# Reworked RMS-norm statistics and row broadcast, early PSUM seeding of the first parked MLP group, and prefetched loads in the output projection

A Trainium2 kernel in Tile, reviewed for correctness before it was run.

## The reference

~~~python
import math
import jax, jax.numpy as jnp
from jax import lax
import numpy as np
D_MODEL = 1024
BATCH = 1
SEQ = 1024
DEPTH = 2
CHUNK = 64
MEM_LEN = 256
N_MIXERS = 2
N_A = (DEPTH + 1) // 2
N_B = DEPTH // 2
D_LRU = D_MODEL // 2
LRU_BLOCKS = 8
LRU_BLK = D_LRU // LRU_BLOCKS
CONV_WIDTH = 4
LRU_C = 8.0
FOX_HEADS = 8
FOX_HD = 64
FOX_WIDTH = FOX_HEADS * FOX_HD
Q_BLOCK = 128
XA_HEADS = 4
XA_HD = 128
XA_WIDTH = XA_HEADS * XA_HD
D_FF = 4 * D_MODEL
EPS = 1e-6
NEG_INF = -1e30
kernel_name = "hybrid_rglru_fox_memxattn_trunk"
def rms_norm(x, g):
    xf = x.astype(jnp.float32)
    y = xf * lax.rsqrt(jnp.mean(xf * xf, axis=-1, keepdims=True) + EPS)
    return (y * g.astype(jnp.float32)).astype(x.dtype)
def _lin_combine(left, right):
    a1, b1 = left
    a2, b2 = right
    return a1 * a2, a2 * b1 + b2
def rglru_group(h, w_in, conv_w, conv_b, w_r, b_r, w_i, b_i, lam):
    B, S, _ = h.shape
    proj = h @ w_in
    u, gate, xq = jnp.split(proj, [D_LRU, 2 * D_LRU], axis=-1)
    u = lax.conv_general_dilated(
        u, conv_w[:, None, :].astype(u.dtype), window_strides=(1,),
        padding=[(CONV_WIDTH - 1, 0)], dimension_numbers=("NWC", "WIO", "NWC"),
        feature_group_count=D_LRU) + conv_b
    ub = u.reshape(B, S, LRU_BLOCKS, LRU_BLK)
    r = jax.nn.sigmoid(jnp.einsum("bsnc,ncd->bsnd", ub, w_r).reshape(B, S, D_LRU) + b_r)
    i = jax.nn.sigmoid(jnp.einsum("bsnc,ncd->bsnd", ub, w_i).reshape(B, S, D_LRU) + b_i)
    log_a = -LRU_C * r.astype(jnp.float32) * jax.nn.softplus(-lam.astype(jnp.float32))
    a = jnp.exp(log_a)
    b = jnp.sqrt(-jnp.expm1(2.0 * log_a)) * (i.astype(jnp.float32) * u.astype(jnp.float32))
    _, hs = lax.associative_scan(_lin_combine, (a, b), axis=1)
    y = hs.astype(h.dtype) * jax.nn.gelu(gate, approximate=True)
    return y, xq
def fox_group(h, w_in, b_f, q_gain, k_gain):
    B, S, _ = h.shape
    n_qb = S // Q_BLOCK
    proj = h @ w_in
    q, k, v, f_logit, xq = jnp.split(
        proj, [FOX_WIDTH, 2 * FOX_WIDTH, 3 * FOX_WIDTH, 3 * FOX_WIDTH + FOX_HEADS], axis=-1)
    q = rms_norm(q.reshape(B, S, FOX_HEADS, FOX_HD), q_gain)
    k = rms_norm(k.reshape(B, S, FOX_HEADS, FOX_HD), k_gain)
    v = v.reshape(B, S, FOX_HEADS, FOX_HD)
    log_f = jax.nn.log_sigmoid(f_logit.astype(jnp.float32) + b_f.astype(jnp.float32))
    c = jnp.cumsum(log_f, axis=1).transpose(0, 2, 1)
    kh = k.transpose(0, 2, 1, 3)
    vh = v.transpose(0, 2, 1, 3)
    q_blocks = q.reshape(B, n_qb, Q_BLOCK, FOX_HEADS, FOX_HD).transpose(1, 0, 3, 2, 4)
    c_blocks = c.reshape(B, FOX_HEADS, n_qb, Q_BLOCK).transpose(2, 0, 1, 3)
    q_pos = jnp.arange(S, dtype=jnp.int32).reshape(n_qb, Q_BLOCK)
    k_pos = jnp.arange(S, dtype=jnp.int32)
    scale = 1.0 / math.sqrt(FOX_HD)
    def one_block(args):
        qb, cb, pos = args
        s = jnp.einsum("bhqd,bhkd->bhqk", qb, kh).astype(jnp.float32) * scale
        s = s + cb[..., :, None] - c[:, :, None, :]
        s = jnp.where(pos[:, None] >= k_pos[None, :], s, NEG_INF)
        p = jax.nn.softmax(s, axis=-1)
        return jnp.einsum("bhqk,bhkd->bhqd", p.astype(vh.dtype), vh)
    o = lax.map(one_block, (q_blocks, c_blocks, q_pos))
    o = o.transpose(1, 0, 3, 2, 4).reshape(B, S, FOX_WIDTH)
    return o, xq
def memory_group(xq, mem, g_mem, w_kv, q_gain, k_gain):
    B, S, _ = xq.shape
    M = mem.shape[1]
    kv = rms_norm(mem, g_mem) @ w_kv
    k, v = jnp.split(kv, [XA_WIDTH], axis=-1)
    q = rms_norm(xq.reshape(B, S, XA_HEADS, XA_HD), q_gain)
    k = rms_norm(k.reshape(B, M, XA_HEADS, XA_HD), k_gain)
    v = v.reshape(B, M, XA_HEADS, XA_HD)
    s = jnp.einsum("bshd,bmhd->bhsm", q, k).astype(jnp.float32) * (1.0 / math.sqrt(XA_HD))
    p = jax.nn.softmax(s, axis=-1)
    o = jnp.einsum("bhsm,bmhd->bshd", p.astype(v.dtype), v)
    return o.reshape(B, S, XA_WIDTH)
def sqrelu_mlp(h, w1, w2):
    return jnp.square(jax.nn.relu(h @ w1)) @ w2
def setup_inputs(seed: int = 0) -> dict:
    key = jax.random.key(seed)
    ks = jax.random.split(key, 32)
    f32 = jnp.float32
    def nrm(k, shape, fan_in):
        return jax.random.normal(k, shape, f32) * (fan_in ** -0.5)
    def gain(k, shape):
        return 1.0 + 0.05 * jax.random.normal(k, shape, f32)
    def small(k, shape):
        return 0.02 * jax.random.normal(k, shape, f32)
    x = jax.random.normal(ks[0], (BATCH, SEQ, D_MODEL), f32)
    mem = jax.random.normal(ks[1], (BATCH, MEM_LEN, D_MODEL), f32)
    a_c = jax.random.uniform(ks[2], (N_A, D_LRU), f32, 0.9, 0.999)
    s_lam = a_c ** (1.0 / LRU_C)
    lru_lambda = jnp.log(s_lam) - jnp.log1p(-s_lam)
    return {
        "x": x,
        "mem": mem,
        "norm_mix": gain(ks[3], (DEPTH, D_MODEL)),
        "norm_mem": gain(ks[4], (DEPTH, D_MODEL)),
        "w_mem_kv": nrm(ks[5], (DEPTH, D_MODEL, 2 * XA_WIDTH), D_MODEL),
        "xa_q_gain": gain(ks[6], (DEPTH, XA_HD)),
        "xa_k_gain": gain(ks[7], (DEPTH, XA_HD)),
        "w_out": nrm(ks[8], (DEPTH, D_LRU + XA_WIDTH, D_MODEL), D_LRU + XA_WIDTH),
        "norm_mlp": gain(ks[9], (DEPTH, D_MODEL)),
        "w_mlp_in": nrm(ks[10], (DEPTH, D_MODEL, D_FF), D_MODEL),
        "w_mlp_out": nrm(ks[11], (DEPTH, D_FF, D_MODEL), D_FF),
        "w_in_a": nrm(ks[12], (N_A, D_MODEL, 2 * D_LRU + XA_WIDTH), D_MODEL),
        "conv_w": nrm(ks[13], (N_A, CONV_WIDTH, D_LRU), CONV_WIDTH),
        "conv_b": small(ks[14], (N_A, D_LRU)),
        "w_rgate": nrm(ks[15], (N_A, LRU_BLOCKS, LRU_BLK, LRU_BLK), LRU_BLK),
        "b_rgate": small(ks[16], (N_A, D_LRU)),
        "w_igate": nrm(ks[17], (N_A, LRU_BLOCKS, LRU_BLK, LRU_BLK), LRU_BLK),
        "b_igate": small(ks[18], (N_A, D_LRU)),
        "lru_lambda": lru_lambda,
        "w_in_b": nrm(ks[19], (N_B, D_MODEL, 3 * FOX_WIDTH + FOX_HEADS + XA_WIDTH), D_MODEL),
        "b_forget": jax.random.uniform(ks[20], (N_B, FOX_HEADS), f32, 1.0, 6.0),
        "fox_q_gain": gain(ks[21], (N_B, FOX_HD)),
        "fox_k_gain": gain(ks[22], (N_B, FOX_HD)),
    }
def reference(x, mem, norm_mix, norm_mem, w_mem_kv, xa_q_gain, xa_k_gain, w_out,
              norm_mlp, w_mlp_in, w_mlp_out, w_in_a, conv_w, conv_b, w_rgate, b_rgate,
              w_igate, b_igate, lru_lambda, w_in_b, b_forget, fox_q_gain, fox_k_gain):
    for layer in range(DEPTH):
        h = rms_norm(x, norm_mix[layer])
        j = layer // N_MIXERS
        if layer % N_MIXERS == 0:
            y_mix, xq = rglru_group(h, w_in_a[j], conv_w[j], conv_b[j], w_rgate[j], b_rgate[j],
                                    w_igate[j], b_igate[j], lru_lambda[j])
        else:
            y_mix, xq = fox_group(h, w_in_b[j], b_forget[j], fox_q_gain[j], fox_k_gain[j])
        y_mem = memory_group(xq, mem, norm_mem[layer], w_mem_kv[layer],
                             xa_q_gain[layer], xa_k_gain[layer])
        x = x + jnp.concatenate([y_mix, y_mem], axis=-1) @ w_out[layer]
        x = x + sqrelu_mlp(rms_norm(x, norm_mlp[layer]), w_mlp_in[layer], w_mlp_out[layer])
    return x
_drawn_inputs = setup_inputs
def setup_inputs(seed=0):
    import zlib
    import numpy as np
    out = dict(_drawn_inputs(seed))
    spreads = {}
    factors = {'norm_mem': 8.0,
     'xa_q_gain': 8.0,
     'xa_k_gain': 8.0,
     'b_rgate': 34.062,
     'b_igate': 29.835,
     'fox_q_gain': 22.446,
     'fox_k_gain': 22.699}
    for name, (base, spread) in spreads.items():
        noise = np.random.default_rng([zlib.crc32(name.encode()), seed]).standard_normal(out[name].shape)
        drawn = base * np.exp(spread * noise) if base else spread * noise
        out[name] = __import__('jax').numpy.asarray(drawn.astype(out[name].dtype))
    for name, factor in factors.items():
        out[name] = (out[name] * factor).astype(out[name].dtype)
    return out
~~~

## The kernel before

This version passed the check below.

Parts that the change does not touch are left out, as marked.

~~~python
import math
from collections import deque
from contextlib import ExitStack
import concourse.bass as bass
import concourse.tile as tile
from concourse import mybir
from concourse.masks import make_identity
from concourse._compat import with_exitstack
F32 = mybir.dt.float32
F32R = mybir.dt.float32r
I32 = mybir.dt.int32
AF = mybir.ActivationFunctionType
ALU = mybir.AluOpType
AX = mybir.AxisListType
PSUM = bass.MemoryType.PSUM
DRAM = bass.MemoryType.DRAM
P = 128
S = 1024
D = 1024
H = 512
KD = 8
M = 256
DFF = 4096
EPS = 1e-6
# ... lines 25 to 27 left out
MAGIC = 12582912.0
BIG = 3.0e38
GELU_C = math.sqrt(2.0 / math.pi)
PCOLS = {}
# ... lines 32 to 41 left out
NPAR = _layout()
class Slots:
    def __init__(self, pool, dtype, free, held):
        self.pool, self.dtype, self.free_, self.held = pool, dtype, free, held
    def get(self):
# ... lines 47 to 50 left out
        t = self.pool.tile([P, H], self.dtype, tag=f"u{i}", bufs=1, name=f"{'f' if self.dtype == F32 else 'r'}{i}_{k}")
# ... lines 52 to 58 left out
    LATER = 100
class Unit:
    HOME = {"a11": "a11", "a12": "a12", "a22": "a22", "S3": "a11", "S4": "a12", "S1": "a21"}
    ALL = ("a11", "a12", "S2", "S3", "S1", "a22", "S4")
# ... lines 63 to 77 left out
stream = [0]
def drain(g):
    for _ in g:
        pass
def advance(g, n=1):
    live = True
    for _ in range(n):
# ... lines 85 to 100 left out
TUNE = {
# ... lines 102 to 128 left out
class Builder:
    NU = 86
    NRING = 3
    PB = {"pj": 2, "s": 2, "pt": 3, "o": 1}
    def __init__(self, ctx, tc, ins, out):
        self.tc, self.nc, self.ins, self.out = tc, tc.nc, ins, out
        nc = self.nc
        cst = ctx.enter_context(tc.tile_pool(name="cst", bufs=1))
        self.sm = ctx.enter_context(tc.tile_pool(name="sm", bufs=2))
        self.ps = ctx.enter_context(tc.tile_pool(name="ps", bufs=1, space=PSUM))
        self.dr = ctx.enter_context(tc.tile_pool(name="dr", bufs=1, space=DRAM))
        self.cst = cst
        up = ctx.enter_context(tc.tile_pool(name="up", bufs=1))
        free, held = deque((i, 0, 0) for i in range(self.NU)), []
        self.R = Slots(up, F32R, free, held)
        self.F = Slots(up, F32, free, held)
        self.wraw = [cst.tile([P, 1056], F32, name=f"wr{i}") for i in range(4)]
        self.ubuf = [self.wraw[3][:, i * 520:i * 520 + H + 3] for i in range(2)]
        self.whi = [cst.tile([P, 1056], F32R, name=f"wh{i}") for i in range(self.NRING)]
        self.wlo = [cst.tile([P, 1056], F32R, name=f"wl{i}") for i in range(self.NRING)]
        self.par = cst.tile([P, NPAR], F32, name="par")
        nc.sync.dma_start(self.par, ins["par"])
        self.ident = cst.tile([P, P], F32, name="ident")
        self.ones = cst.tile([P, P], F32, name="ones")
        nc.vector.memset(self.ones, 1.0)
        make_identity(nc, self.ident)
        self.cD = cst.tile([P, 1], F32, name="cD")
        nc.vector.memset(self.cD, 1.0 / D)
        self.conv = False
        self.grp = None
        self.grp_prev, self.grp_cur = [], []
        self.plan = []
        self.wpos = self.wload = self.wrawn = 0
        self.rs_tok = [None, None]
        self.vx = [None, None]
        self.rsb = [None, None]
        self.ss = [None, None]
        self.uid = 0
        self.done = set()
        self.parked = {}
        self.stp = {}
        self.tst = {}
        self.xres = {}
        self.xg = [None, None]
        self.ymix = [None, None]
        self.hs = [None, None]
        self.ymem = [None, None]
        self.xqs = [None, None]
        warm = self.psum("pt")
        for _ in range(18):
            nc.tensor.matmul(warm[:, :P], lhsT=self.ones, rhs=self.ones, start=True, stop=True)
    def nm(self, s):
        self.uid += 1
        return f"{s}_{self.uid}"
# ... lines 183 to 185 left out
    def psum(self, tag):
        return self.ps.tile([P, 512], F32, tag=tag, bufs=self.PB[tag], name=self.nm("ps" + tag))
    def small(self, n, tag, bufs=2):
        return self.sm.tile([P, n], F32, tag=tag, bufs=bufs, name=self.nm(tag))
    def after(self, later, earlier):
        self.tc.add_manual_dep(
# ... lines 192 to 207 left out
    def share(self):
        own, keep = {}, {}
        for j, e in enumerate(self.plan):
# ... lines 211 to 213 left out
            if k in own:
                if k not in keep:
                    keep[k] = [self.dr.tile([P, full], F32R, name=self.nm("wsp")) for _ in range(2)]
# ... lines 217 to 220 left out
        keep[k] = [self.dr.tile([P, 1024], F32R, name=self.nm("wsp")) for _ in range(2)]
# ... lines 222 to 253 left out
    HALF = 528
# ... lines 255 to 298 left out
    def _wunit(self, hi, lo, unit, what):
        V = self.nc.vector
# ... lines 301 to 319 left out
    def wpair(self):
# ... lines 321 to 323 left out
        return [self._wbuf(j) for j in (i, i + 1)]
    def mm(self, out, terms, behind=None):
        n = len(terms)
        for j, (a, b) in enumerate(terms):
# ... lines 328 to 337 left out
    def t3(ah, al, bh, bl):
        return [(ah, bh), (ah, bl), (al, bh)]
    def rsqrt(self, v, n, tag, bufs=2):
        nc = self.nc
        y = self.small(n, tag, bufs)
# ... lines 343 to 349 left out
    def log1p_exp_negabs(self, z, n, tag):
        nc = self.nc
        V = nc.vector
# ... lines 353 to 377 left out
        return e
    def sqacc(self, k, h, xt, behind=None):
        nc = self.nc
        sq = self.F.get()
        i = nc.scalar.activation(sq[:, :H], xt, AF.Square)
        if behind is not None:
            self.after(i, behind)
        if k == 0:
            self.ss[h] = sq
        else:
            nc.vector.tensor_tensor(self.ss[h][:, :H], self.ss[h][:, :H], sq[:, :H], ALU.add)
            self.F.put(sq)
    def sq_pe(self, m, h, xt, behind=None):
        sq = self.F.get()
        i = self.nc.scalar.activation(sq[:, :H], xt, AF.Square)
        if behind is not None:
            self.after(i, behind)
        if m == 0:
            self.stp[h] = [None, []]
        self.stp[h][1].append((m, sq))
        self.sq_mm(h, 4)
    def sq_mm(self, h, keep):
        if self.stp[h][0] is None:
            self.stp[h][0] = self.psum("o")
        st, todo = self.stp[h]
        while len(todo) > keep:
            m, sq = todo.pop(0)
            for t in range(4):
                self.nc.tensor.matmul(st[:, t:t + 1], lhsT=sq[:, t * P:(t + 1) * P], rhs=self.cD,
                                      start=(m == 0 and t == 0), stop=(m == 7), skip_group_check=True)
            self.F.put(sq)
    def tok_sums(self, src, n, tag, behind=None):
        nc = self.nc
        st = self.small(2 * n, tag, 1)
        xs = [self.F.get() for _ in range(2 * n)]
        for k, x in enumerate(xs):
            nc.sync.dma_start(x[:, :H], src[k // 2, :, k % 2 * H:(k % 2 + 1) * H])
        for t in range(n):
            for j in range(2):
                x = xs[2 * t + j]
                i = nc.scalar.activation(x[:, :H], x[:, :H], AF.Square, scale=1.0 / math.sqrt(D),
                                         accum_out=st[:, j * n + t:j * n + t + 1])
                if behind is not None:
                    self.after(i, behind)
        self.F.put(*xs)
        return st
    def tok_var(self, v, st, n):
        self.nc.vector.scalar_tensor_tensor(v, st[:, :n], EPS, st[:, n:], ALU.add, ALU.add)
    def split(self, xt, g, n=H, behind=None):
        hi, lo = self.R.get(), self.R.get()
        self.last_hi = self.nc.scalar.activation(hi[:, :n], xt, AF.Copy, scale=g)
        if behind is not None:
            self.after(self.last_hi, behind)
        self.nc.vector.scalar_tensor_tensor(lo[:, :n], xt, g, hi[:, :n].bitcast(F32), ALU.mult, ALU.subtract)
        return hi, lo
    def split_sb(self, src, n=H, behind=None):
        hi, lo = self.R.get(), self.R.get()
        i = self.nc.scalar.activation(hi[:, :n], src, AF.Copy)
        if behind is not None:
            self.after(i, behind)
        self.nc.vector.tensor_tensor(lo[:, :n], src, hi[:, :n].bitcast(F32), ALU.subtract)
        return hi, lo
    def norm_fin(self, h, bcast, behind=None):
        drain(self.norm_fin_g(h, bcast, behind))
    def norm_fin_g(self, h, bcast, behind=None):
        nc = self.nc
        ss = None
        if h in self.tst:
            pass
        elif h in self.stp:
            self.sq_mm(h, 0)
            st = self.stp.pop(h)[0]
        else:
            ss = self.ss[h]
            st = self.psum("o")
            for t in range(4):
                self.mm(st[:, t:t + 1], [(ss[:, t * P:(t + 1) * P], self.cD)], behind if t == 0 else None)
        self.vx[h] = self.small(4, f"vx{h}")
        if h in self.tst:
            self.tok_var(self.vx[h], self.tst.pop(h), 4)
        else:
            nc.vector.tensor_scalar(self.vx[h], st[:, :4], EPS, None, ALU.add)
        self.rs_tok[h] = self.rsqrt(self.vx[h], 4, f"rst{h}")
        if ss is not None:
            self.F.put(ss)
        if bcast:
            yield
            dg = self.F.get()
            for t in range(4):
                nc.gpsimd.tensor_scalar(dg[:, t * P:(t + 1) * P], self.ident, self.rs_tok[h][:, t:t + 1], 0.0, ALU.mult, ALU.add)
            pb = self.psum("o")
            self.mm(pb, [(self.ones, dg[:, :H])])
            self.rsb[h] = dg
            nc.scalar.activation(dg[:, :H], pb, AF.Copy)
    def load_x(self, k, h, src):
        x = self.F.get()
        self.nc.sync.dma_start(x[:, :H], src[k, :, h * H:(h + 1) * H])
        return x
    def norm_split(self, h, g, src, stats):
        xs = self.xg[h] = []
        ahead = deque()
        for k in range(8):
            while k + len(ahead) < min(8, k + 4):
                ahead.append(self.load_x(k + len(ahead), h, src))
            x = ahead.popleft()
            if stats:
                self.sqacc(k, h, x[:, :H])
            xs.append(self.split(x[:, :H], self.pc(g, k)))
            self.F.put(x)
# ... lines 487 to 510 left out
    def xg_free(self, h):
        for hi, lo in self.xg[h]:
            self.R.put(hi, lo)
    def tok_proj(self, xs, t, ws, n, tag="pj"):
        ps = self.psum(tag)
        c = slice(t * P, (t + 1) * P)
# ... lines 517 to 522 left out
        return ps
    def raw_stats(self, ps, raw, st, hd, dve):
        nc = self.nc
        if dve:
# ... lines 527 to 529 left out
        if st is not None:
            self.raw_sums(raw, st, hd, M)
    def raw_sums(self, raw, st, hd, n):
        nc = self.nc
        sq = self.F.get()
# ... lines 535 to 637 left out
    def xattn(self, h):
# ... lines 639 to 673 left out
        def values(pr):
            pend = None
            o = None
            def pv(hd, mt, ph, pl, o):
                vh, vl = self.vM[mt]
                c = slice(hd * P, (hd + 1) * P)
# ... lines 680 to 711 left out
    def plan_mv(self, name, idx=range(4)):
        for i in idx:
            self.plan.append(self.ent(name, i, 1024, 2))
    def proj_T(self, xs, tag="pj"):
        wh, wl = self.wnext()
        ps = self.psum(tag)
# ... lines 718 to 723 left out
    def lru_init(self):
        nc = self.nc
        self.halo = [self.cst.tile([P, 3], F32, name=f"halo{m}") for m in range(4)]
        self.hsl = [self.cst.tile([P, 1], F32, name=f"hsl{m}") for m in range(4)]
        for m in range(4):
            nc.vector.memset(self.halo[m], 0.0)
    def lru_setup(self):
        nc = self.nc
        lam = self.pc("lam", 0, 4)
        L = self.log1p_exp_negabs(lam, 4, "spl")
# ... lines 734 to 736 left out
        self.sp4 = self.cst.tile([P, 4], F32, name="sp4")
        self.sp8 = self.cst.tile([P, 4], F32, name="sp8")
# ... lines 739 to 772 left out
    def lru_gate(self, h, m, ps):
        nc = self.nc
        g, t = self.F.get(), self.F.get()
        G, T = g[:, :H], t[:, :H]
# ... lines 777 to 783 left out
    def lru_scan(self, h, ri):
        nc = self.nc
        V = nc.vector
# ... lines 787 to 807 left out
        for m in range(4):
            r, i = ri[m]
            inv = r0s[m]
            V.tensor_tensor(r[:, n], r[:, n], inv[:, n], ALU.mult)
            nc.gpsimd.tensor_scalar(inv[:, n], inv[:, n], -2.0, -1.0, ALU.mult, ALU.add)
            V.scalar_tensor_tensor(i[:, n], i[:, n], -1.0, r[:, n], ALU.mult, ALU.mult)
            V.tensor_tensor_scan(r[:, n], inv[:, n], i[:, n], 0.0 if h == 0 else self.hsl[m], ALU.mult, ALU.add)
# ... lines 815 to 828 left out
    def outproj_tail(self, k):
        t = [[self.R.get() for _ in range(2)] for _ in range(2)]
        for a, d in zip(t, self.keep[k]):
            for j in range(2):
                self.nc.gpsimd.dma_start(a[j], d[:, j * H:(j + 1) * H])
        return t
    def outproj(self, h, ks, src, dst, gain, last, banks=("pj",), tail=None):
        nc = self.nc
        per = 8 // len(ks)
        for m in range(8):
            x = self.load_x(m, h, src)
            if tail is not None and m > 5:
                wh, wl = (a[m - 6] for a in tail)
            elif m % per == 0:
                wh, wl = self.wnext()
            ps = self.psum(banks[m % len(banks)])
            terms = []
            for i, k in enumerate(ks):
                i += m % per * len(ks) if tail is None or m < 6 else 0
                c = slice(i * P, (i + 1) * P)
                terms += self.t3(wh[:, c], wl[:, c], *(self.ymix[h][k] if k < 4 else self.ymem[h][k - 4]))
            yield from self.mmq(ps, terms, 6)
            xv = x[:, :H]
            nc.vector.tensor_tensor(xv, xv, ps, ALU.add)
            if last:
                self.sqacc(m, h, xv) if gain is None else self.sq_pe(m, h, xv)
            if dst is not None:
                nc.sync.dma_start(dst[m, :, h * H:(h + 1) * H], xv)
            if last and gain is not None:
                self.xquad(gain, m, x)
            else:
                self.F.put(x)
            yield
        for k in ks:
            self.R.put(*(self.ymix[h][k] if k < 4 else self.ymem[h][k - 4]))
        for a in tail or ():
            self.R.put(*a)
    def outproj2(self, h, k0, k1, src, gain, side):
        nc = self.nc
        tags = ["pj", "pj", "s", "s", "pt", "pt", "pt"]
        n = len(tags)
        pss = []
        def terms(ks, ws):
# ... lines 872 to 876 left out
        def part(ps, ks, first, last):
            ts = terms(ks, self.wnext())
            for j, (a, b) in enumerate(ts):
                nc.tensor.matmul(ps, lhsT=a, rhs=b, start=(first and j == 0), stop=(last and j == len(ts) - 1))
                if j == 5:
                    yield
        for m in range(n):
            pss.append(self.psum(tags[m]))
            yield from part(pss[m], k0, True, False)
            advance(side, 2)
            yield
        drain(side)
        for m in range(8):
            x = self.load_x(m, h, src)
            if m == n:
                pss.append(self.psum("pj"))
                yield from part(pss[m], k0, True, False)
            yield from part(pss[m], k1, False, True)
            xv = x[:, :H]
            nc.vector.tensor_tensor(xv, xv, pss[m], ALU.add)
            self.sq_pe(m, h, xv)
            nc.sync.dma_start(self.xs[m, :, h * H:(h + 1) * H], xv)
            self.xquad(gain, m, x)
            yield
        for k in k0 + k1:
            self.R.put(*(self.ymix[h][k] if k < 4 else self.ymem[h][k - 4]))
    def kv_gw_free(self):
        self.kv_free()
        for a, b in self.gw:
            self.R.put(a, b)
        yield
    def xquad(self, gain, m, x):
        nc = self.nc
        V = nc.vector
        n = slice(0, H)
        if m % 2 == 0:
            if m == 0:
                self.tp = {k: [None] * 4 for k in ("t1", "t2", "t3", "t4", "b22")}
                self.later = {k: [] for k in ("t3", "t1", "t4", "b22")}
            self.x12 = x, self.load_x(m, 0, self.xs)
            return
        q = m // 2
        x12, x11 = self.x12
        x21, x22 = self.load_x(m, 0, self.xs), x
        ga, gb = self.pc(gain, m - 1), self.pc(gain, m)
        V.tensor_tensor(x11[:, n], x12[:, n], x11[:, n], ALU.subtract)
        nc.scalar.activation(x11[:, n], x11[:, n], AF.Copy, scale=ga)
        t2, t3 = self.F.get(), self.F.get()
        V.scalar_tensor_tensor(t2[:, n], x22[:, n], gb, x11[:, n], ALU.mult, ALU.subtract)
# ... lines 926 to 937 left out
    def plan_unit(self, name, i, names=Unit.ALL):
# ... lines 939 to 941 left out
        return u
    def plan_mlp(self, l, parked, wait):
        for g in wait:
            self.plan_unit("w1", 8 * l + g, Unit.ALL[1:2])
        for g in range(8):
            self.plan_unit("w1", 8 * l + g, Unit.ALL[2:] if g in parked + wait else Unit.ALL)
            self.plan_unit("w2", 8 * l + g)
    def product(self, banks, parts, start, done=None):
# ... lines 950 to 974 left out
    def mlp_park(self, g, pause=False):
# ... lines 976 to 982 left out
        def done(o, ps):
# ... lines 984 to 986 left out
            kept.append(c)
        yield from self.product([self.psum("pj") for _ in range(2)], b21, True, done)
        kept = t + kept
        if g:
            d = self.dr.tile([4, P, H], F32, name=self.nm("park"))
            for i, f in enumerate(kept):
                self.nc.sync.dma_start(d[i], f[:, n])
            self.F.put(*kept)
            self.parked[g] = d
        else:
            self.parked[g] = kept
    def mlp_back(self, g):
        if g in self.parked:
            d = self.parked[g]
            self.parked[g] = [self.F.get() for _ in range(4)]
            for i, f in enumerate(self.parked[g]):
                self.nc.sync.dma_start(f[:, :H], d[i])
    def mlp_z(self, l, g, hook):
        nc = self.nc
        V = nc.vector
        n = slice(0, H)
        xp = dict(self.tp, b11=self.xg[0][0::2], b21=self.xg[0][1::2])
        A = [self.psum("pt") for _ in range(2)]
        hz = self.hz = [dict() for _ in range(2)]
        hp = self.hp = {}
        def run(banks, key, start, done):
            hook(key)
            yield from self.product(banks, xp[key], start, done)
            if g == 7:
                for a, b in xp[key]:
                    self.R.put(a, b)
        def c11(o, ps):
            self.plus(hz[o]["b11"], ps)
            self.relu2(hz[o]["b11"], hz[o]["b11"][:, n], 0)
        t, t2, w = [], [], []
        if g in self.parked:
            t = self.parked.pop(g)
            for o in range(2):
                hz[o]["b11"] = t[2 + o]
            t = t[:2]
            for o in range(2):
                if g:
                    nc.scalar.activation(A[o], t[o][:, n], AF.Copy)
                else:
                    nc.tensor.matmul(A[o], lhsT=self.ident, rhs=t[o][:, n], start=True, stop=True)
            self.F.put(*t)
            yield
        else:
            yield from run(A, "b11", True, self.copies(t))
            for o in range(2):
                hz[o]["b11"] = t[o]
            yield from run([self.psum("pj") for _ in range(2)], "b21", True, c11)
        yield from run(A, "t2", False, self.copies(t2))
        C = [self.psum("s") for _ in range(2)]
# ... lines 1041 to 1073 left out
    def mlp_out(self, l, g, mid, side=None):
        nc = self.nc
        V = nc.vector
        n = slice(0, H)
        hp = self.hp
        def run(banks, key, start, done, ahead=None):
            if side is not None and key in ("t2", "t3", "t1", "t4"):
                advance(side)
# ... lines 1082 to 1097 left out
        def held(a):
# ... lines 1099 to 1106 left out
            return first, then
        def keep(a, b):
            if b == 0 and self.xres:
                return held(a)
# ... lines 1111 to 1131 left out
        A = [self.psum(k) for k in ("s", "s", "pj", "pj")]
        more = ("pt", "pt", "pt", "o")
        c11, c21, c22 = keep(0, 0), keep(1, 0), keep(1, 1)
        yield from run(A, "b11", True, c11[0])
        yield from run([self.psum(k) for k in more], "b21", True, c11[1], "t3")
        mid()
        yield from run(A, "t2", False, c21[0], "t1")
        C = [self.psum(k) for k in more]
        acc = [self.load_x(2 * q, 1, self.xs) for q in range(4)] if last else None
        yield from run(C, "t3", True, c22[0], "t4")
        yield from run(A, "t1", False, c22[1], "b22")
        yield from run(C, "t4", False, c21[1])
        yield from run(A, "b22", False, end)
    def mlp(self, l, wait, nxt=None):
        nf = self.norm_fin_g(1, True)
        ahead = {"b11": "t3", "b21": "t1", "t2": "t4", "t3": "b22"}
        def hook0(key):
            if key in ahead:
                self.xsplit(ahead[key])
            if key in ("t2", "t3"):
                advance(nf)
        def hook7(key):
            if key == "t2" and nxt is not None:
                advance(nxt)
            if key == "t1" and not l:
                self.xres = {m: self.load_x(m, 0, self.xs) for m in (0, 2, 4, 6, 1, 3, 5, 7)}
            if key == "t1" and l:
                self.acc = [self.load_x(2 * q, 0, self.xs) for q in range(4)]
        def feed(p):
            for _ in p:
                if 1 in self.stp:
                    self.sq_mm(1, max(0, len(self.stp[1][1]) - 1))
        for p in wait:
            for k in ("t3", "t1"):
                self.xsplit(k)
            feed(p)
        for g in range(8):
            if g == 0 and g in self.parked:
                for k in ("t3", "t1"):
                    self.xsplit(k)
            feed(self.mlp_z(l, g, hook0 if g == 0 else hook7 if g == 7 else lambda key: None))
            if g == 7:
                self.F.put(*self.rsb)
            drain(self.mlp_out(l, g, lambda: self.mlp_back(g + 1), nxt if g == 7 else None))
    def fox_setup(self):
        nc = self.nc
        self.tri = self.cst.tile([P, P], F32, name="tri")
        nc.gpsimd.memset(self.tri, 1.0)
        nc.gpsimd.affine_select(out=self.tri, in_=self.tri, pattern=[[1, P]], base=0,
                                channel_multiplier=-1, compare_op=ALU.is_ge, fill=0.0)
        self.idr = self.cst.tile([P, P], F32R, name="idr")
        nc.scalar.activation(self.idr, self.ident, AF.Copy)
        self.msk = self.cst.tile([P, P], F32R, name="msk")
        t = self.F.get()
        nc.gpsimd.memset(t[:, :P], 0.0)
        nc.gpsimd.affine_select(out=t[:, :P], in_=t[:, :P], pattern=[[-1, P]], base=0,
                                channel_multiplier=1, compare_op=ALU.is_ge, fill=1.0e30)
        nc.scalar.activation(self.msk, t[:, :P], AF.Copy)
        self.F.put(t)
        self.gk8 = self.cst.tile([P, 1], F32, name="gk8")
        nc.vector.tensor_scalar(self.gk8, self.pc("fk"), -0.125, None, ALU.mult)
        self.cs = self.dr.tile([2, 32, P], F32, name="cscr")
        self.fraw = {}
        self.kk = {}
        self.yscr = self.dr.tile([4, P, H], F32, name="yscr")
# ... lines 1197 to 1247 left out
    def fox_decay(self, h, fl):
        nc = self.nc
        L = self.log1p_exp_negabs(fl, 32, "lf")
        nc.vector.scalar_tensor_tensor(fl, fl, 0.0, L, ALU.min, ALU.subtract)
        yield
        pp = self.psum("o")
# ... lines 1254 to 1266 left out
        self.carry = pre3[:, :, 4]
        c3 = self.small(32, "cc", 1)
        nc.vector.tensor_tensor(c3.rearrange("p (a t) -> p a t", t=4),
                                pp[:, 0:32].rearrange("p (a t) -> p a t", t=4), pre3[:, :, 0:4], ALU.add)
        yield
        pt = self.psum("pt")
        nc.tensor.transpose(pt[:32, :P], c3, self.ident)
        ct = self.sm.tile([32, P], F32, tag="ct", bufs=1, name=self.nm("ct"))
        nc.vector.tensor_copy(ct, pt[:32, :P])
        nc.sync.dma_start(self.cs[h], ct)
        yield
    def fox_pair(self, h, pr):
        nc = self.nc
        c, i = pr // 2, pr % 2
        raw = self.fraw[(h, c)]
        heads = ((0, slice(0, 64), slice(64, 128)), (1, slice(64, 128), slice(0, 64)))
        qs = []
        pt = self.psum("pt")
        for t in range(4):
            nc.tensor.transpose(pt[:, t * P:(t + 1) * P], raw[t][:, M + i * P:M + (i + 1) * P], self.ident)
        g = self.pc("fq")
        for _, a, b in heads:
            hi, lo = self.R.get(), self.R.get()
            nc.scalar.activation(hi[a, :], pt[a, :], AF.Copy, scale=g[a, :])
            nc.scalar.activation(hi[b, :], pt[a, :], AF.Copy, scale=g[a, :])
            nc.vector.scalar_tensor_tensor(lo[a, :], pt[a, :], g[a, :], hi[a, :].bitcast(F32), ALU.mult, ALU.subtract)
            nc.gpsimd.tensor_copy(lo[b, :], lo[a, :].bitcast(F32))
            qs.append((hi, lo))
        pt = self.psum("pt")
        for t in range(4):
            nc.tensor.transpose(pt[:, t * P:(t + 1) * P], raw[t][:, i * P:(i + 1) * P], self.ident)
        g = self.gk8
        for j, a, b in heads:
            k = self.R.get()
            nc.scalar.activation(k[a, :], pt[a, :], AF.Copy, scale=g[a, :])
            nc.vector.scalar_tensor_tensor(k[b, :], pt[a, :], g[a, :], k[a, :].bitcast(F32), ALU.mult, ALU.subtract)
            self.kk[(h, 2 * pr + j)] = k
        if i:
            self.F.put(*self.fraw.pop((h, c)))
        return [(qs[j], [self.kk[(b, 2 * pr + j)] for b in range(h + 1)]) for j in range(2)]
    def fox_ck(self, h, hd):
        ck = []
        for b in range(h + 1):
            c = self.F.get()
            self.nc.sync.dma_start(c[:, :H], self.cs[b, hd * 4:(hd + 1) * 4].rearrange("a b -> (a b)").unsqueeze(0).broadcast_to([P, H]))
            ck.append(c)
        return ck
    def fox_scores(self, h, hd, qk, ps, ck):
        nc = self.nc
        qs, ks = qk
        for i in range(4):
            row, mn = [], None
            for b in range(h + 1):
                n = H if b < h else (i + 1) * P
                sp = self.psum("s")
                c = slice(i * P, (i + 1) * P)
                for a, q in enumerate(qs):
                    nc.tensor.matmul(sp[:, :n], lhsT=q[:, c], rhs=ks[b][:, :n], start=(a == 0), stop=(a == 1 and b < h))
                if b == h:
                    nc.tensor.matmul(sp[:, i * P:n], lhsT=self.idr, rhs=self.msk, start=False, stop=True)
                s = self.F.get()
                m2 = self.small(1, f"mn{b}", 3)
                nc.vector.tensor_tensor_reduce(s[:, :n], sp[:, :n], ck[b][:, :n], 1.0,
                                               BIG if mn is None else mn, ALU.add, ALU.min, accum_out=m2)
                mn = m2
                row.append((s, n))
            sm = self.small(2, "fsm", 3)
            for b, (s, n) in enumerate(row):
                self.tab("e", s[:, :n], s[:, :n], AF.Exp, bias=mn, scale=-1.0, accum_out=sm[:, b:b + 1])
            if h:
                nc.vector.tensor_tensor(sm[:, 0:1], sm[:, 0:1], sm[:, 1:2], ALU.add)
            rc = self.small(1, "frc", 3)
            nc.vector.reciprocal(rc, sm[:, 0:1])
# ... lines 1340 to 1346 left out
        self.F.put(*ck)
    def fox_pv(self, h, hd, ps):
        nc = self.nc
        o = self.psum("o")
# ... lines 1351 to 1418 left out
    def run(self):
        self.xs = self.dr.tile([8, P, S], F32, name="xspill")
# ... lines 1421 to 1459 left out
        def in_u0():
            nf = self.norm_fin_g(0, True)
            ps = []
            self.lru_init()
            for m in range(4):
                ps.append((yield from self.proj_T(self.xg[0], "pj" if m < 2 else "s")))
                if m == 0:
                    drain(nrm[0])
                if m == 1:
                    nf = self.norm_fin_g(0, True, self.lastmm)
                if 0 < m < 3:
                    advance(nf)
                    yield
                if m == 2:
                    for j in range(2):
                        ucs[0][j] = self.lru_u(0, j, ps[j])
                    self.lru_setup()
                    advance(kv, 2)
                if m > 1:
                    ucs[0][m] = self.lru_u(0, m, ps[m])
                    yield
        def in_g0():
            self.tst[1] = self.tok_sums(xk[4:], 4, "tst1", self.wact)
            for m in range(4):
                if m == 2:
                    self.norm_fin(1, True)
                for _ in range(4):
                    advance(kv)
                    yield
                ps = yield from self.proj_T(self.xg[0])
                for j in TUNE["gj"][m]:
                    ris[0][j] = self.lru_gates(0, j, ucs[0][j])
                gts[0].append(self.lru_gate(0, m, ps))
                yield
            self.F.put(self.rsb[0])
            drain(kv)
        def in_u1():
            for m in range(4):
# ... lines 1498 to 1501 left out
        def in_g1():
            for m in range(4):
                ps = yield from self.proj_T(self.xg[1])
                gts[1].append(self.lru_gate(1, m, ps))
                yield
            self.F.put(self.rsb[1])
        side = nrm[1]
        drain(in_u0())
        weave(in_g0(), side, TUNE["in_a0"])
        drain(side)
        lru0 = chain(self.lru_scan(0, ris[0]), self.lru_out(0, gts[0]))
        weave(self.xq_proj(0), lru0, TUNE["xq0"])
        drain(lru0)
        self.xg_free(0)
        xa0 = self.xattn(0)
        weave(self.xq_proj(1), xa0, TUNE["xq1"])
        weave(in_u1(), xa0, TUNE["in_u1"])
        drain(xa0)
        for m in range(4):
            ris[1][m] = self.lru_gates(1, m, ucs[1][m])
        side = chain(self.xattn(1), self.lru_scan(1, ris[1]))
        weave(in_g1(), side, TUNE["in_g1"])
        self.xg_free(1)
        side = chain(side, self.lru_out(1, gts[1]))
        weave(self.outproj(0, K_M + K_X, xT, self.xs, None, True, ('pj', 's', 'pt')), side, TUNE["op0"])
        side = chain(side, self.kv_gw_free())
        ns = self.norm_split(0, "gmlp0", self.xs, False)
        self.norm_fin(0, True)
        weave(self.outproj2(1, K_M, K_X, xT, "gmlp0", side), ns, TUNE["op1"])
        drain(ns)
        kv = self.kv(1)
        self.mlp(0, (), kv)
        self.fox_setup()
        advance(kv, 2)
        weave(kv, self.norm_split_back(0, "gmix1"), 1.0)
        self.vst = {}
        xq = self.xq_proj(0, 1)
        advance(xq, 4)
        self.norm_fin(0, False, self.lastmm)
        drain(xq)
        xa = self.xattn(0)
        weave(self.fox_proj(0, 0), xa, TUNE["fp00"])
        drain(xa)
        fx = self.fox(0)
        opm = self.outproj(0, K_M, self.xs, self.xs, None, False)
        weave(self.fox_proj(0, 1), self.norm_split(1, "gmix1", self.xs, True), 0.5)
        self.norm_fin(1, False)
        self.xg_free(0)
        def second():
# ... lines 1551 to 1556 left out
        weave(self.fox_proj(1, 1), fx, TUNE["r_f1"])
        self.xg_free(1)
        def early():
            for i in range(4):
                y = self.F.get()
                nc.sync.dma_start(y[:, :H], self.yscr[i])
                self.ymix[0].append(self.split_sb(y[:, :H]))
                self.F.put(y)
            yield from self.outproj(0, K_X, self.xs, self.xs, None, True)
            self.norm_fin(0, True)
            ns = self.norm_split(0, "gmlp1", self.xs, False)
            op = self.outproj(1, K_M, self.xs, self.xs, None, False)
            for k, _ in enumerate(op):
                if k % 4 == 3:
                    advance(ns)
                yield
            drain(ns)
            tail.extend(self.outproj_tail(("wout1x", 3)))
            for g in TUNE["park"]:
                yield from self.mlp_park(g)
        tail = []
        weave(early(), fx, TUNE["opx"])
        drain(fx)
        for v in self.vst.values():
            self.R.put(v)
        wait = [self.mlp_park(g, True) for g in TUNE["wait"]]
        for p in wait:
            while next(p) is not None:
                pass
        drain(self.outproj(1, K_X, self.xs, self.xs, "gmlp1", True, ("pj", "s", "pt"), tail))
        self.mlp(1, wait)
@with_exitstack
def kernel_body(ctx: ExitStack, tc: tile.TileContext, ins, out):
    Builder(ctx, tc, ins, out).run()
def _pack(inp):
    import numpy as np
    f = {k: np.ascontiguousarray(np.asarray(v)) for k, v in inp.items()}
    C = np.ascontiguousarray
    def st(w):
        k, n = w.shape
        return C(w.reshape(k // P, P, n // P, P).transpose(2, 1, 0, 3).reshape(n // P, P, k))
# ... lines 1598 to 1607 left out
    wa = f["w_in_a"][0]
    o["wina"] = st(C(wa[:, 0:1024]))
    o["wxqa"] = mv(C(wa[:, 1024:1536]))
    wb = f["w_in_b"][0]
# ... lines 1612 to 1652 left out
    put("fq", np.tile(f["fox_q_gain"][0], 2)[:, None])
    put("fk", np.tile(f["fox_k_gain"][0], 2)[:, None])
# ... lines 1655 to 1657 left out
def kernel(**inputs):
# ... lines 1659 to 1664 left out
    for name, a in arrays.items():
        feed[f"in_{name}_dram"] = a
        args[name] = nc.dram_tensor(f"in_{name}_dram", a.shape, mybir.dt.from_np(a.dtype), kind="ExternalInput").ap()
    out = nc.dram_tensor("out_0_dram", (8, P, S), F32, kind="ExternalOutput").ap()
# ... lines 1669 to 1674 left out
~~~

## The change

The change takes normalisation work off TensorE and shortens the bubbles around the MLP entry. Squares of the second half are kept in SBUF and summed on VectorE a few at a time, then reduced by one short set of matmuls. Several reciprocal-norm rows are now broadcast by a transpose and a small DRAM round trip instead of a diagonal-times-ones matmul. The first parked MLP group is seeded into PSUM by ScalarE before the waiting groups finish, residual tiles are loaded up to three deep, and some small DMAs move to the GpSimd queue.

~~~diff
--- before.py
+++ after.py
@@ -165,9 +165,9 @@
         self.ss = [None, None]
         self.uid = 0
         self.done = set()
         self.parked = {}
-        self.stp = {}
+        self.sqs = []
         self.tst = {}
         self.xres = {}
         self.xg = [None, None]
         self.ymix = [None, None]
@@ -386,27 +386,19 @@
             self.ss[h] = sq
         else:
             nc.vector.tensor_tensor(self.ss[h][:, :H], self.ss[h][:, :H], sq[:, :H], ALU.add)
             self.F.put(sq)
-    def sq_pe(self, m, h, xt, behind=None):
+    def sq_keep(self, xt):
         sq = self.F.get()
-        i = self.nc.scalar.activation(sq[:, :H], xt, AF.Square)
-        if behind is not None:
-            self.after(i, behind)
-        if m == 0:
-            self.stp[h] = [None, []]
-        self.stp[h][1].append((m, sq))
-        self.sq_mm(h, 4)
-    def sq_mm(self, h, keep):
-        if self.stp[h][0] is None:
-            self.stp[h][0] = self.psum("o")
-        st, todo = self.stp[h]
-        while len(todo) > keep:
-            m, sq = todo.pop(0)
-            for t in range(4):
-                self.nc.tensor.matmul(st[:, t:t + 1], lhsT=sq[:, t * P:(t + 1) * P], rhs=self.cD,
-                                      start=(m == 0 and t == 0), stop=(m == 7), skip_group_check=True)
-            self.F.put(sq)
+        self.nc.scalar.activation(sq[:, :H], xt, AF.Square)
+        self.sqs.append(sq)
+    def sq_add(self, n):
+        n = min(n, len(self.sqs) - 1)
+        a = self.sqs[0]
+        for _ in range(n):
+            b = self.sqs.pop()
+            self.nc.vector.tensor_tensor(a[:, :H], a[:, :H], b[:, :H], ALU.add)
+            self.F.put(b)
     def tok_sums(self, src, n, tag, behind=None):
         nc = self.nc
         st = self.small(2 * n, tag, 1)
         xs = [self.F.get() for _ in range(2 * n)]
@@ -443,12 +435,12 @@
         nc = self.nc
         ss = None
         if h in self.tst:
             pass
-        elif h in self.stp:
-            self.sq_mm(h, 0)
-            st = self.stp.pop(h)[0]
         else:
+            if h and self.sqs:
+                self.sq_add(8)
+                self.ss[h] = self.sqs.pop()
             ss = self.ss[h]
             st = self.psum("o")
             for t in range(4):
                 self.mm(st[:, t:t + 1], [(ss[:, t * P:(t + 1) * P], self.cD)], behind if t == 0 else None)
@@ -459,9 +451,19 @@
             nc.vector.tensor_scalar(self.vx[h], st[:, :4], EPS, None, ALU.add)
         self.rs_tok[h] = self.rsqrt(self.vx[h], 4, f"rst{h}")
         if ss is not None:
             self.F.put(ss)
-        if bcast:
+        if bcast == "row":
+            yield
+            pt = self.psum("o")
+            nc.tensor.transpose(pt[:4, :P], self.rs_tok[h], self.ident)
+            ct = self.sm.tile([4, P], F32, tag="rt", bufs=2, name=self.nm("rt"))
+            nc.vector.tensor_copy(ct, pt[:4, :P])
+            d = self.dr.tile([4, P], F32, name=self.nm("rrow"))
+            nc.gpsimd.dma_start(d, ct)
+            dg = self.rsb[h] = self.F.get()
+            nc.gpsimd.dma_start(dg[:, :H], d.rearrange("a b -> (a b)").unsqueeze(0).broadcast_to([P, H]))
+        elif bcast:
             yield
             dg = self.F.get()
             for t in range(4):
                 nc.gpsimd.tensor_scalar(dg[:, t * P:(t + 1) * P], self.ident, self.rs_tok[h][:, t:t + 1], 0.0, ALU.mult, ALU.add)
@@ -834,10 +836,13 @@
         return t
     def outproj(self, h, ks, src, dst, gain, last, banks=("pj",), tail=None):
         nc = self.nc
         per = 8 // len(ks)
+        ahead = deque()
         for m in range(8):
-            x = self.load_x(m, h, src)
+            while m + len(ahead) < min(8, m + 3):
+                ahead.append(self.load_x(m + len(ahead), h, src))
+            x = ahead.popleft()
             if tail is not None and m > 5:
                 wh, wl = (a[m - 6] for a in tail)
             elif m % per == 0:
                 wh, wl = self.wnext()
@@ -850,9 +855,9 @@
             yield from self.mmq(ps, terms, 6)
             xv = x[:, :H]
             nc.vector.tensor_tensor(xv, xv, ps, ALU.add)
             if last:
-                self.sqacc(m, h, xv) if gain is None else self.sq_pe(m, h, xv)
+                self.sqacc(m, h, xv) if gain is None else self.sq_keep(xv)
             if dst is not None:
                 nc.sync.dma_start(dst[m, :, h * H:(h + 1) * H], xv)
             if last and gain is not None:
                 self.xquad(gain, m, x)
@@ -893,9 +898,9 @@
                 yield from part(pss[m], k0, True, False)
             yield from part(pss[m], k1, False, True)
             xv = x[:, :H]
             nc.vector.tensor_tensor(xv, xv, pss[m], ALU.add)
-            self.sq_pe(m, h, xv)
+            self.sq_keep(xv)
             nc.sync.dma_start(self.xs[m, :, h * H:(h + 1) * H], xv)
             self.xquad(gain, m, x)
             yield
         for k in k0 + k1:
@@ -1005,9 +1010,9 @@
         nc = self.nc
         V = nc.vector
         n = slice(0, H)
         xp = dict(self.tp, b11=self.xg[0][0::2], b21=self.xg[0][1::2])
-        A = [self.psum("pt") for _ in range(2)]
+        A = self.z0 if g == 0 and g in self.parked else [self.psum("pt") for _ in range(2)]
         hz = self.hz = [dict() for _ in range(2)]
         hp = self.hp = {}
         def run(banks, key, start, done):
             hook(key)
@@ -1026,10 +1031,8 @@
             t = t[:2]
             for o in range(2):
                 if g:
                     nc.scalar.activation(A[o], t[o][:, n], AF.Copy)
-                else:
-                    nc.tensor.matmul(A[o], lhsT=self.ident, rhs=t[o][:, n], start=True, stop=True)
             self.F.put(*t)
             yield
         else:
             yield from run(A, "b11", True, self.copies(t))
@@ -1142,8 +1145,9 @@
         yield from run(A, "t1", False, c22[1], "b22")
         yield from run(C, "t4", False, c21[1])
         yield from run(A, "b22", False, end)
     def mlp(self, l, wait, nxt=None):
+        nc = self.nc
         nf = self.norm_fin_g(1, True)
         ahead = {"b11": "t3", "b21": "t1", "t2": "t4", "t3": "b22"}
         def hook0(key):
             if key in ahead:
@@ -1158,10 +1162,14 @@
             if key == "t1" and l:
                 self.acc = [self.load_x(2 * q, 0, self.xs) for q in range(4)]
         def feed(p):
             for _ in p:
-                if 1 in self.stp:
-                    self.sq_mm(1, max(0, len(self.stp[1][1]) - 1))
+                if self.sqs:
+                    self.sq_add(1 + l)
+        if 0 in self.parked:
+            self.z0 = [self.psum("pt") for _ in range(2)]
+            for o in range(2):
+                nc.scalar.activation(self.z0[o], self.parked[0][o][:, :H], AF.Copy)
         for p in wait:
             for k in ("t3", "t1"):
                 self.xsplit(k)
             feed(p)
@@ -1272,9 +1280,9 @@
         pt = self.psum("pt")
         nc.tensor.transpose(pt[:32, :P], c3, self.ident)
         ct = self.sm.tile([32, P], F32, tag="ct", bufs=1, name=self.nm("ct"))
         nc.vector.tensor_copy(ct, pt[:32, :P])
-        nc.sync.dma_start(self.cs[h], ct)
+        nc.gpsimd.dma_start(self.cs[h], ct)
         yield
     def fox_pair(self, h, pr):
         nc = self.nc
         c, i = pr // 2, pr % 2
@@ -1307,9 +1315,9 @@
     def fox_ck(self, h, hd):
         ck = []
         for b in range(h + 1):
             c = self.F.get()
-            self.nc.sync.dma_start(c[:, :H], self.cs[b, hd * 4:(hd + 1) * 4].rearrange("a b -> (a b)").unsqueeze(0).broadcast_to([P, H]))
+            self.nc.gpsimd.dma_start(c[:, :H], self.cs[b, hd * 4:(hd + 1) * 4].rearrange("a b -> (a b)").unsqueeze(0).broadcast_to([P, H]))
             ck.append(c)
         return ck
     def fox_scores(self, h, hd, qk, ps, ck):
         nc = self.nc
@@ -1481,9 +1489,9 @@
         def in_g0():
             self.tst[1] = self.tok_sums(xk[4:], 4, "tst1", self.wact)
             for m in range(4):
                 if m == 2:
-                    self.norm_fin(1, True)
+                    self.norm_fin(1, "row")
                 for _ in range(4):
                     advance(kv)
                     yield
                 ps = yield from self.proj_T(self.xg[0])
@@ -1525,9 +1533,9 @@
         side = chain(side, self.lru_out(1, gts[1]))
         weave(self.outproj(0, K_M + K_X, xT, self.xs, None, True, ('pj', 's', 'pt')), side, TUNE["op0"])
         side = chain(side, self.kv_gw_free())
         ns = self.norm_split(0, "gmlp0", self.xs, False)
-        self.norm_fin(0, True)
+        self.norm_fin(0, "row")
         weave(self.outproj2(1, K_M, K_X, xT, "gmlp0", side), ns, TUNE["op1"])
         drain(ns)
         kv = self.kv(1)
         self.mlp(0, (), kv)
@@ -1562,12 +1570,15 @@
                 nc.sync.dma_start(y[:, :H], self.yscr[i])
                 self.ymix[0].append(self.split_sb(y[:, :H]))
                 self.F.put(y)
             yield from self.outproj(0, K_X, self.xs, self.xs, None, True)
-            self.norm_fin(0, True)
+            nf = self.norm_fin_g(0, "row")
+            advance(nf)
             ns = self.norm_split(0, "gmlp1", self.xs, False)
             op = self.outproj(1, K_M, self.xs, self.xs, None, False)
             for k, _ in enumerate(op):
+                if k == 8:
+                    drain(nf)
                 if k % 4 == 3:
                     advance(ns)
                 yield
             drain(ns)
@@ -1582,9 +1593,9 @@
         wait = [self.mlp_park(g, True) for g in TUNE["wait"]]
         for p in wait:
             while next(p) is not None:
                 pass
-        drain(self.outproj(1, K_X, self.xs, self.xs, "gmlp1", True, ("pj", "s", "pt"), tail))
+        drain(self.outproj(1, K_X, self.xs, self.xs, "gmlp1", True, ("pt", "s", "pj"), tail))
         self.mlp(1, wait)
 @with_exitstack
 def kernel_body(ctx: ExitStack, tc: tile.TileContext, ins, out):
     Builder(ctx, tc, ins, out).run()
~~~

## The check

The check is the build for the chip, then a run in the instruction-level simulator with its race detector on. The run must end, and the outputs must be finite and agree with the reference within bounds. The ways it can end:

A. it passes
B. a data race: two accesses to the same memory (SBUF, PSUM or DRAM) that nothing orders, a PSUM bank conflict among them
C. a semaphore race: a wait that different increments can meet, or an increment or clear that is not ordered with a wait and can change what the wait sees
D. deadlock or hang: instructions wait on each other for ever, whether the build finds the cycle, the simulator stops, or the run times out
E. NaN or inf turns up in an output or on the way
F. wrong values: finite, but they differ from the reference by more than the check allows
G. a read of memory that was never written or still holds another tile's data, or an access out of bounds
H. the build refuses the kernel: no space, an operand or instruction that the hardware rules do not allow, or a check of the builder such as low-precision accumulation
I. the chip stops the program with an error

## The review, before the run

**PSUM seed `z0` (least trusted).** Group 0 used to be seeded with an identity matmul and `start=True`. It is now seeded by `nc.scalar.activation(self.z0[o], self.parked[0][o][:, :H], AF.Copy)`, after which product `t2` runs with `start=False`. The Trainium skill's PSUM page says ScalarE writes never set the written bits, so the seed survives only if an earlier matmul set them on all 512 columns.

Fox transposes leave `pt` banks in doubt, since each covers only 128 columns. The bank order of the last `outproj` decides the matter.
- With `("pj","s","pt")`, `pt` served m=2 and 5, which is two of its three slots.
- With `("pt","s","pj")`, it serves m=0, 3 and 6. Each is a full 128x512 group with its own start.

If the slots rotate, all three banks carry full bits before `z0` is written. Nothing traced between m=6 and `z0` uses `pt`, and groups g>0 already rely on ScalarE seeds. Residual risk: an allocator that hands the same slot to all three tiles.

**`z0` lifetime.** It holds two of three `pt` banks through `feed(p)` of the waiting groups. The visible second half of `mlp_park` takes only `pj`, and `norm_fin_g` takes `o`. No slot cycle is visible. The attribute exists only if group 0 was parked before `mlp(1)`. Were 0 in `TUNE["wait"]` instead, the lookup would fail, but the placement of the guard suggests it is in `park`.

**Squares.** `sq_keep` appends eight tiles. `sq_add` clamps with `min(n, len(self.sqs) - 1)`, so one tile always remains. `norm_fin_g(1, ...)` calls `sq_add(8)`, takes that tile as `ss`, and returns its slot after `rsqrt`. `if h and self.sqs` keeps half 0 from taking them. The list is empty again before `norm_fin(1, False)`. Each square is issued before `xquad` takes x.

**Row broadcast.** `rs_tok` is [128,4], and its transpose gives `ct[t,p]`. Flattening `a b` gives token t*128+p, the order the diagonal matmul produced. The DRAM tile `rrow` has a unique name, and Tile tracks its write and read. The shapes and idioms match the existing `cs` path. Both uses of `o` finish inside one trace step. Neither DMA casts.

**Delayed `nf` in `early`.** The first `advance` returns `ss`. `drain(nf)` runs at k==8. With K_M of four, `op` yields at least once per m, plus yields from `mmq` over 12 terms with a step of 6, so k reaches 8. `norm_split` does not read `rsb`, and `mlp_park` runs after.

**`outproj` prefetch.** Loads of m+1 and m+2 precede the store of m, but they touch different `[m]` slices. The earlier pass over the same half is traced first. The prefetch holds at most three x tiles at once.

**Slot count of 86.** In the last `outproj` near m=7: `ymix` 8, `tail` 4, `xg` 16, parked and waiting 6 to 8, squares 8, `rsb` 1, quad results and temporaries about 26. That is roughly 70. `outproj2` comes to a similar figure. `early` beside `fx` gains two tiles and cannot be counted fully here.

**SBUF space.** `rt` adds 2 x 512 bytes per partition. The pool (86 x 2048) and weight buffers (10 x 4224) already take about 213 KiB, so a tight fit is a real build risk.

**GpSimd queue.** The `cs` write and `fox_ck` reads change queue only. Tile generates the waits, and `outproj_tail` already sends DMAs of this size there.

**Numerics.** An fp32 sum on VectorE replaces fp32 accumulation in PSUM, and the transpose moves values unchanged. The difference is rounding only.

Chances: A 0.67, B 0.02, C 0.01, D 0.05, E 0.02, F 0.11, G 0.02, H 0.09, I 0.01.

Forecast: A

## The result

The version passed the check. It also gave the right result on a Trainium2 chip.

## Why

**No run isolates a cause.** One version before and one after are shown, and both passed. No run with a part left out is shown, so the points below rest on reading the code, with the pass as confirmation of the whole.

**The ScalarE seed.** Group 0 is now seeded by `nc.scalar.activation(self.z0[o], self.parked[0][o][:, :H], AF.Copy)` and product `t2` follows with `start` false. The review gives the rule: a ScalarE write sets no written bit, so the bits must already be set on the columns that `t2` adds to.

The last `outproj` before `mlp(1, wait)` now uses `("pt", "s", "pj")`. By `banks[m % len(banks)]`, `pt` serves m = 0, 3 and 6, one tile for each of its three slots if the slots rotate. Each is a full 512-column group, and each is read by `nc.vector.tensor_tensor(xv, xv, ps, ALU.add)` before its slot is free. In the printed code no `pt` tile is taken between m = 6 and `z0`.

The old order gave `pt` only m = 2 and 5. One slot could then have kept the bits of an earlier user, for example four 128-column transposes. If each of those starts its own group, only the last one's columns stay set. On the clear columns `t2` would overwrite the seed, giving finite wrong values. This slip was not run.

**The lifetime of `z0`.** It holds two of the three `pt` slots while the waiting groups finish. The visible tail of `mlp_park` takes `pj`, and `norm_fin_g` takes `o`, so neither needs a slot that `z0` holds. Later `mlp_z` uses the same tiles through `A = self.z0 if g == 0 and g in self.parked`. Had it kept a fresh `self.psum("pt")` there, `t2` would have run on tiles that no seed had been written to (not run).

**The square list.** `n = min(n, len(self.sqs) - 1)` never pops the tile that `a` names. `self.sq_add(8)` in `norm_fin_g` finishes whatever `feed` has not added, and the following pop empties the list. Without the clamp a pop could take `a` itself, add it to itself and return its slot, and any further pop would find the list empty. The test `if h and ...` keeps a call for half 0 off half 1's squares, though in the printed order the list is empty at every such call.

**The row broadcast.** The transpose of `rs_tok` gives `ct[t, p]`, and `rearrange("a b -> (a b)")` reads it as token t*128 + p, the layout that the four diagonal blocks gave. The write to `d` and the broadcast read both go on the GpSimd queue. The Trainium skill, "DMA: Bandwidth & Descriptors", says a shared queue does not order such a pair. The order comes from the dependency that Tile tracks on `d` and turns into a wait.

**The delayed half of `nf`.** `if k == 8: drain(nf)` needs at least nine yields from `op`. The plain `yield` at the end of each of the eight trips gives only k = 0 to 7, so the drain depends on at least one yield from `mmq`, whose body is left out. With none, `self.rsb[0]` would still name an old tile. The correct output fits the drain having run.

**The prefetch.** `outproj` loads trips m + 1 and m + 2 before it stores trip m. Each moved load names a different `[m]` slice from the stores it now precedes, so no load needs a store of the same pass.

**What stays open.** The contents of `TUNE["park"]` and `TUNE["wait"]`, the bodies of `product` and `mmq`, the first part of `mlp_park`, and the actual slot given to each `pt` tile are not printed. Nor is the remaining SBUF space. The pass shows only that the two `rt` buffers fit.

## On a chip

The chip run was right, so for that run nothing the simulator could miss was decisive. The Trainium skill, "PSUM — Partial Sum Buffer", says the written bits persist from earlier kernels and that a mistake with them raises no error. Here the code's own full-width groups on `pt` appear to set them first, which rests on the printed code and not on a trace of the slots.

## The review in hindsight

The forecast was right. The step that decided it was the bank count in the last `outproj`: "`pt` served m=2 and 5, which is two of its three slots" against m = 0, 3 and 6 after the change. It tied the reordered bank list to the seed without a matmul, two edits far apart in the code.

One step was firmer than its evidence. The review says "plus yields from `mmq` over 12 terms with a step of 6, so k reaches 8". The printed trips alone give only k = 0 to 7, so the claim rests on a body that is left out. The conclusion agrees with the result, but the margin should have been stated.

The 9 per cent for a build refusal came from adding about 213 KiB of pool and weight buffers. The earlier version already carried all of that and built. Only the increment, two `rt` buffers of 512 bytes per partition, was new. The slot total of roughly 70 of 86 is an estimate that the pass is consistent with but does not confirm.

## What to carry to other kernels

When a PSUM seed moves from a matmul to ScalarE or VectorE, find the last matmul group on every slot the seed may get and check that it set the written bits on every column, in every 32-partition quadrant, of the accumulation. When a generator's remainder is drained at a fixed yield count, count the yields and see which function supplies the last one needed. When the issuing queue of a dependent DMA pair changes, look for the tracked dependency, because the queue itself does not make the second DMA wait for the first one's data.
